# A change to a kernel

A Trainium2 kernel in raw Bass. Each change is traced through the code before it is run; then its result is given, and at the end why.

## The inputs

From the reference program:

~~~python
D_MODEL = 1024
BATCH = 1
SEQ = 256
DEPTH = 1
MIX_WIDTH = D_MODEL
MLA_WIDTH = MIX_WIDTH // 2
RET_WIDTH = MIX_WIDTH - MLA_WIDTH
MLA_HEADS = 4
MLA_NOPE_DIM = 128
MLA_ROPE_DIM = 64
MLA_QK_DIM = MLA_NOPE_DIM + MLA_ROPE_DIM
MLA_V_DIM = MLA_WIDTH // MLA_HEADS
MLA_Q_RANK = 256
MLA_KV_RANK = 128
Q_BLOCK = 128
RET_HEADS = 4
RET_HEAD_DIM = RET_WIDTH // RET_HEADS
RET_CHUNK = 128
MEM_TOKENS = 256
CROSS_HEADS = 4
CROSS_HEAD_DIM = D_MODEL // CROSS_HEADS
N_GROUPS = 4
EXPERTS_PER_GROUP = 8
N_EXPERTS = N_GROUPS * EXPERTS_PER_GROUP
TOP_K = 2
EXPERT_FF = 256
ROPE_BASE = 10000.0
EPS = 1e-6
NEG_INF = -1e30
IN_SPLITS = (MLA_Q_RANK, MLA_KV_RANK, MLA_ROPE_DIM, RET_WIDTH, RET_WIDTH, RET_WIDTH, RET_WIDTH)
IN_COLS = sum(IN_SPLITS)
D_RNN = D_MODEL
RG_HEADS = 4
RG_BLOCK = D_RNN // RG_HEADS
RG_C = 8.0
CONV4_WIDTH = 4
D_CONV = D_MODEL
CONV3_WIDTH = 3
D_FF = ((8 * D_MODEL + 3 * 256 - 1) // (3 * 256)) * 256
PLE_DIM = 256
W_IN = sum(IN_SPLITS_2)
def setup_inputs(seed=0):
    out = dict(first_inputs(seed))
    for name, value in second_inputs(seed + 1).items():
        if name != "x":
            out[name + "_2"] = value
    return out
def setup_inputs(seed=0):
    import zlib
    import numpy as np
    out = dict(_drawn_inputs(seed))
    spreads = {}
    factors = {'mla_q_norm_g': 7.698,
     'mla_kv_norm_g': 8.0,
     'mla_q_qk_g': 8.0,
     'mla_k_qk_g': 8.0,
     'ret_gn_g': 12.741,
     'cross_norm_g': 8.0,
     'mem_norm_g': 4.609,
     'cross_q_qk_g': 4.7,
     'cross_k_qk_g': 5.085,
     'b_rg_r_2': 200.0,
     'b_rg_i_2': 200.0,
     'g_ple_2': 200.0,
     'moe_norm_g': 8.0,
     'router_b_group': 8.0,
     'router_b_expert': 8.0,
     'g_mix_2': 8.0,
     'conv4_b_2': 64.0,
     'w_rg_r_2': 64.0,
     'w_rg_i_2': 38.0,
     'lru_lambda_2': 50.064,
     'g_ffn_2': 47.667,
     'p_2': 8.0,
     'conv4_w_2': 8.0,
     'w_ple_gate_2': 8.0,
     'w_ple_2': 8.0}
    for name, (base, spread) in spreads.items():
        noise = np.random.default_rng([zlib.crc32(name.encode()), seed]).standard_normal(out[name].shape)
        drawn = base * np.exp(spread * noise) if base else spread * noise
        out[name] = __import__('jax').numpy.asarray(drawn.astype(out[name].dtype))
    for name, factor in factors.items():
        out[name] = (out[name] * factor).astype(out[name].dtype)
    return out
~~~

## The kernel

This version passes the check below. Parts that the changes do not touch are left out, as marked.

~~~python
from contextlib import ExitStack
import numpy as np
import concourse.bass as bass
from concourse import mybir
F32 = mybir.dt.float32
F32R = mybir.dt.float32r
I32 = mybir.dt.int32
ALU = mybir.AluOpType
ACT = mybir.ActivationFunctionType
AX = mybir.AxisListType.X
P = 128
D = 1024
# ... lines 13 to 15 left out
SLOT = 2048
RING = 3
HEADS = 4
NOPE, ROPE, QK = 128, 64, 192
CROSS = 256
GROUPS, PER_GROUP = 4, 8
EXPERTS = GROUPS * PER_GROUP
# ... lines 23 to 59 left out
def program(nc, a, out, ctx):
    def sb(name, shape, dt=F32):
        return ctx.enter_context(nc.sbuf_tensor(name, shape, dt))
    sems = {}
    def sem(name):
        if name not in sems:
            sems[name] = ctx.enter_context(nc.semaphore(name))
        return sems[name]
    bank = [ctx.enter_context(nc.psum_tensor(f"bank{b}", [P, 512], F32)) for b in range(8)]
    stage = sb("stage", [P, RING, SLOT])
    w_hi = sb("w_hi", [P, RING, SLOT], F32R)
# ... lines 71 to 76 stand in the diff
    aT_lo = sb("aT_lo", [P, 2, 2 * P], F32R)
    cT_hi = sb("cT_hi", [P, 3, 2 * P], F32R)
    cT_lo = sb("cT_lo", [P, 3, 2 * P], F32R)
# ... lines 80 to 95 left out
    r_bias = sb("r_bias", [P, GROUPS + EXPERTS])
    CHOICES = GROUPS + EXPERTS
# ... lines 98 to 112 left out
    head_sums, head_inv, head_rstd = (sb(n, [P, 16]) for n in ("head_sums", "head_inv", "head_rstd"))
# ... lines 114 to 118 left out
    logits = sb("logits", [P, T, GROUPS + EXPERTS])
    diffs = sb("diffs", [P, T, GROUPS + PER_GROUP])
    exps = sb("exps", [P, T, GROUPS + PER_GROUP])
    route = sb("route", [P, 9, T * EXPERTS])
    lam_t = sb("lam_t", [P, 6, KD])
    half = sb("half", [P, 1])
# ... lines 125 to 131 left out
    arena = attention_memory.enter_context(nc.sbuf_tensor("arena", [P, arena_words], F32))
# ... lines 133 to 164 left out
    qk_r = [xs[:, :, 256 * w:256 * w + 256].rearrange("p t (h d) -> p t h d", h=HEADS) for w in (0, 1)]
    attention_memory.close()
    recurrent_memory = ExitStack()
    def rb(name, shape, dt=F32):
        return recurrent_memory.enter_context(nc.sbuf_tensor(name, shape, dt))
# ... lines 170 to 180 left out
    def eb(name, shape, dt=F32):
        return expert_memory.enter_context(nc.sbuf_tensor(name, shape, dt))
# ... lines 183 to 193 left out
    slot_gates = eb("slot_gates", [P, EXPERTS])
# ... lines 195 to 201 left out
    before = []
# ... lines 203 to 219 left out
    U_MOE = len(before)
    U_HEADS = U_MOE + 3 * EXPERTS
# ... lines 222 to 234 left out
        last += [columns(a["w_ple_gate_2"][0], 512 * c, 512, h) for h in range(2)]
    def cols_of(u):
# ... lines 237 to 246 stand in the diff
            self.hi_ready, self.lo_ready = sem(prefix + "w_hi_ready"), sem(prefix + "w_lo_ready")
            self.half_ready, self.unit_done = sem(prefix + "w_half_ready"), sem(prefix + "unit_done")
# ... lines 249 to 277 stand in the diff
                + ["cq", "ckv", "rq0", "rq1", "rk0", "rk1", "rs0", "rs1", "rs2", "ro0", "ro1"]
                + [f"{w}{n}" for w in ("qn", "qr", "kn", "kr") for n in (0, 1)]
# ... lines 280 to 282 left out
                + [f"catc{n}" for n in range(4)] + [f"moe{n}" for n in range(4)] + ["router", "logits", "rank"]
# ... lines 284 to 295 left out
    def product(eng, name):
        b, g = where[name]
        eng.wait_ge(filled[b - 4], g + 1)
        return bank[b]
# ... lines 300 to 312 left out
    small_loads += [
# ... lines 314 to 323 left out
        (r_bias[:, GROUPS:], a["router_b_expert"].to_broadcast([P, EXPERTS])),
# ... lines 325 to 327 left out
    for n, g in enumerate(("mla_q_qk_g", "mla_k_qk_g")):
        small_loads.append((nope_g[:, n:n + 1], a[g][0, 0:NOPE].rearrange("(p k) -> p k", k=1)))
        small_loads.append((rope_g[:, n], a[g][:, NOPE:QK].to_broadcast([P, ROPE])))
# ... lines 331 to 345 left out
    NORMS = ("mem", "attn", "crossq", "moe", "mix", "ffn", "ple", "final")
    TURNED = ("mem", "attn", "cat", "crossq", "catc", "moe", "mix", "ffn", "ple")
    def high_ready(eng, name, n):
        eng.wait_ge(sem("xT_hi"), 4 * TURNED.index(name) + n)
    def copy_half(eng, name, j, dst, scale):
        b = product(eng, name)
        return nc.scalar.activation(dst, b[:, 256 * j:256 * j + 256], ACT.Copy, scale=scale)
# ... lines 353 to 379 left out
    def routing(dve, then):
        tt, ts, stt = nc.vector.tensor_tensor, nc.vector.tensor_scalar, nc.vector.scalar_tensor_tensor
# ... lines 382 to 389 left out
        def first_of_largest(dst, src, best, n, signal=None):
# ... lines 391 to 409 left out
        then(tt(diffs[:, :, 0:GROUPS], g_logit, over(best, GROUPS), ALU.subtract))
        then(tt(biased, g_logit, r_bias[:, 0:GROUPS].unsqueeze(1).to_broadcast([P, T, GROUPS]), ALU.add))
        first_of_largest(group_hot, biased, best, GROUPS, "group_chosen")
        frees(nc.vector.tensor_copy(rank[:].rearrange("p t g -> p (t g)"), product(dve, "rank")[:, 0:(T + 1) * GROUPS]), "rank")
# ... lines 414 to 423 left out
        tt(diffs[:, :, GROUPS:], mine, over(best, PER_GROUP), ALU.subtract).then_inc(sem("route_diffs"), 1)
# ... lines 425 to 457 left out
    def _(sp):
        for t in range(T):
            sp.dma_start(xs[:, t], a["mem"][0, P * t:P * t + P]).then_inc(sem(f"mem_loaded{t}"), 16)
        load_unit(sp, *before[0], 0)
        load_unit(sp, *before[1], 1)
# ... lines 463 to 485 stand in the diff
            sp.wait_ge(lo_ready, U_HEADS)
            def of_group(w):
                return lambda e: w(first_expert + e)
            swiglu_loads(of_group(gate_w), of_group(up_w), of_group(down_w), 0, PER_GROUP, over)
            sp.wait_ge(over.lo_ready, PER_TURN)
        w_in2 = a["w_in_2"][0].rearrange("(p k) n -> p k n", k=KD)
        rg = [a[w][0].rearrange("h (k p) n -> h p k n", k=2) for w in ("w_rg_r_2", "w_rg_i_2")]
        with sp.Fori(0, HEADS) as h:
            for j, group in enumerate(HEAD_GROUPS):
                if group is None:
                    src = rg[j != RG_R][bass.ds(h, 1)].rearrange("h p k n -> p (h k) n")
                    load_unit(sp, src, 512, U_HEADS + j, UNITS_HEAD, h)
                else:
                    load_unit(sp, w_in2[:, :, bass.ds(h * 256 + group * D, 256)], 2048, U_HEADS + j, UNITS_HEAD, h)
        for n, unit in enumerate(middle):
            load_unit(sp, *unit, U_OUT2 + n)
        gu2 = a["w_gate_up_2"][0].rearrange("(p k) n -> p k n", k=KD)
        down2 = a["w_down_2"][0].rearrange("(c p k) n -> c p (k n)", k=2, p=P)
        swiglu_loads(lambda c: gu2[:, :, bass.ds(c * FF, FF)], lambda c: gu2[:, :, bass.ds(c * FF + D_FF, FF)],
                     lambda c: down2[bass.ds(c, 1)].rearrange("c p n -> p (c n)"), U_FFN, STEPS_FFN)
        for n, unit in enumerate(last):
            load_unit(sp, *unit, U_PLE + n)
        for n in range(4):
            t, at = n // 2, slice(512 * (n % 2), 512 * (n % 2) + 512)
            sp.wait_ge(sem("result"), n + 1)
            sp.dma_start(out[0].rearrange("(t p) d -> p t d", p=P)[:, t, at], embed[:, t, at]).then_inc(sem("stored"), 16)
        sp.wait_ge(sem("stored"), 16 * 4)
    @block.gpsimd
    def _(pool):
        nc.gpsimd.memset(eps_col[:], 1.0)
        nc.gpsimd.memset(half[:], 0.5).then_inc(sem("half_set"), 1)
        pool.wait_ge(sem("mem_loaded1"), 16)
        for dst, src in small_loads:
# ... lines 519 to 525 left out
    def _(act):
        for dst, src in first_loads:
# ... lines 528 to 538 left out
        def root(dst, src, inverse_ready, n=1):
            act.wait_ge(sem(inverse_ready), n)
            return nc.scalar.activation(dst, src, ACT.Sqrt)
# ... lines 542 to 547 left out
        def roots(name):
            n = NORMS.index(name) + 1
            root(rstd[:], inverse[:], "norm_inverse", n).then_inc(sem("norm_rstd"), 1)
            act.wait_ge(sem("norm_rstd"), n)
# ... lines 552 to 555 left out
        def high_parts(name, gain):
            for n in range(4):
                b = product(act, f"{name}{n}")
                if gain is None:
                    ins = nc.scalar.activation(xT_hi[:, 2 * n:2 * n + 2].rearrange("p k t -> p (k t)"), b[:, :], ACT.Copy)
                else:
                    for j in range(2):
                        k = 2 * n + j
                        ins = nc.scalar.activation(xT_hi[:, k], b[:, 256 * j:256 * j + 256], ACT.Copy, scale=norm_g[:, gain, k:k + 1])
                ins.then_inc(sem("xT_hi"), 1)
        def norm(src, ready, name, gain):
            squares(src, xs, ready)
            high_parts(name, gain)
            roots(name)
        def head_squares(src_of, n, width, name, junk):
            for m in range(n):
                to = junk[:, width * (m % 8):width * (m % 8) + width]
# ... lines 573 to 579 stand in the diff
            src = b[0:rows, 0:n]
            if len(dst.shape) == 3:
                src = src.rearrange("p (k n) -> p k n", k=dst.shape[1])
            return nc.scalar.activation(dst, src, ACT.Copy, **kw)
        act.wait_ge(sem("half_set"), 1)
        warm_up(ACT.Sqrt)
        squares(xs, k_cross, [("mem_loaded0", 16)])
# ... lines 587 to 591 left out
        def tables():
# ... lines 593 to 602 left out
            nc.scalar.activation(r_hi[:], r_w[:], ACT.Copy).then_inc(sem("router_hi"), 1)
        for c in range(2):
            splits_to(2 * c + 4)
            act.wait_ge(unit_done, 2 * c + 2)
            for t in range(T):
                ins = nc.scalar.activation(k_cross[:, t, 512 * c:512 * c + 512], pair(C_K + c)[t][:, :], ACT.Copy,
                                           scale=rstd[:, t:t + 1])
            ins.then_inc(chunk_freed[(C_K + c) % 2], 1)
# ... lines 611 to 617 stand in the diff
            for t in range(T):
                ins = nc.scalar.activation(v_cross[:, t, 512 * c:512 * c + 512], pair(C_V + c)[t][:, :], ACT.Copy,
                                           scale=rstd[:, t:t + 1])
            ins.then_inc(chunk_freed[(C_V + c) % 2], 1)
            if c == 0:
# ... lines 623 to 627 left out
                squares(x, xs, [("x_loaded", 16)])
# ... lines 629 to 634 left out
        for t in range(T):
            ins = nc.scalar.activation(latent[:, t], pair(C_LAT)[t][:, 0:448], ACT.Copy, scale=rstd[:, t:t + 1])
# ... lines 637 to 644 left out
        root(lat_rstd[:], lat_inv[:], "lat_inverse").then_inc(sem("lat_rstd"), 1)
        def wide_copy(c, u, dst, name=None):
            act.wait_ge(unit_done, u + 1)
            for t in range(T):
                ins = nc.scalar.activation(dst[:, t], pair(c)[t][:, :], ACT.Copy, scale=rstd[:, t:t + 1])
# ... lines 650 to 662 left out
        for c in range(2):
            for t in range(T):
                ins = nc.scalar.activation(q_mla[:, t, 2 * c:2 * c + 2].rearrange("p h d -> p (h d)"),
                                           pair(C_UQ + c)[t][:, 0:384], ACT.Copy)
# ... lines 667 to 673 left out
        for c in range(2):
            for t in range(T):
                src = pair(C_UKV + c)[t][:, :].rearrange("p (h w d) -> p h w d", h=2, w=2)
                nc.scalar.activation(k_mla[:, t, 2 * c:2 * c + 2, 0:NOPE], src[:, :, 0], ACT.Copy)
                ins = nc.scalar.activation(v_mla[:, t, 2 * c:2 * c + 2], src[:, :, 1], ACT.Copy)
            ins.then_inc(chunk_freed[(C_UKV + c) % 2], 1)
        chunk_read(act, C_UKV)
# ... lines 681 to 687 stand in the diff
                name = "qk"[w] + "nr"[positions] + str(n)
                if positions:
# ... lines 690 to 694 left out
        root(gn_rstd[:], gn_inv[:], "gn_inverse").then_inc(sem("gn_rstd"), 1)
        act.wait_ge(sem("norm_half"), NORMS.index("attn") + 1)
# ... lines 697 to 712 left out
        for c in range(2):
            splits_to(U_CQ + 2 * c + 4)
            wide_copy(C_CQ + c, U_CQ + 2 * c + 1, q_cross[:, :, 512 * c:512 * c + 512])
            chunk_read(act, C_CQ + c)
            for t in range(T):
# ... lines 718 to 729 stand in the diff
            act.wait_ge(sem("cross_top"), n + 1)
            b = bank[where[f"cs{n}"][0]]
# ... lines 732 to 739 left out
        splits_to(U_MOE + 2)
        norm(x, [("x_cross", 2)], "moe", MOE_G)
        for t in range(T):
            nc.scalar.activation(xs_hi[:, t], x[:, t], ACT.Copy, scale=rstd[:, t:t + 1]).then_inc(sem("xs_hi"), 1)
        frees(nc.scalar.activation(logitsT, product(act, "router")[0:CHOICES, 0:T * P], ACT.Copy), "router")
        b = product(act, "logits")
        for t in range(T):
            ins = nc.scalar.activation(logits[:, t], b[:, CHOICES * t:CHOICES * t + CHOICES], ACT.Copy, scale=rstd[:, t:t + 1])
# ... lines 748 to 750 left out
        def swiglu(name, base, steps, scale_of):
# ... lines 752 to 755 left out
            def high(e):
                act.wait_ge(sem(name + "_turned"), e + 1)
                nc.scalar.activation(aT_hi[:].rearrange("p k t -> p (k t)"), bank[6][:, :], ACT.Copy).then_inc(sem(name + "_aT_hi"), 1)
            def step(i, first=False):
                if not first:
                    split_hi(act, SLOT, base + 1, 3, i)
                split_hi(act, SLOT, base + 2, 3, i)
                tanhs(i)
                split_hi(act, SLOT, base + 3, 3, i)
                high(i)
            step(0, first=True)
            with act.Fori(1, steps - 1) as i:
                step(i)
            split_hi(act, SLOT, base + 1 + 3 * (steps - 1))
            split_hi(act, SLOT, base + 3 * steps - 1)
            tanhs(steps - 1)
            high(steps - 1)
        def experts(name, st, base, groups, before_sums=None):
            for k in range(KD):
                act.wait_ge(sem(name + "_gathered"), k + 1)
                gain = norm_g[:, MOE_G, k:k + 1]
                ins = nc.scalar.activation(xg_hi[:, k], part_bank(k)[:, 0:P], ACT.Copy, scale=gain)
                if groups > 1:
                    ins = nc.scalar.activation(later_hi[:, k], part_bank(k)[:, P:P * groups], ACT.Copy, scale=gain)
                ins.then_inc(sem(name + "_xg_hi"), 1)
            act.wait_ge(sem(name + "_gates"), 1)
            nc.scalar.activation(slot_gates[:, 0:PER_GROUP * groups], bank[7][:, 0:PER_GROUP * groups],
                                 ACT.Copy).then_inc(sem(name + "_slot_gates"), 1)
            def tanh_high(g, j, next_up):
                act.wait_ge(st.unit_done, g * PER_TURN + (up_unit(base, j) + 1))
                nc.scalar.activation(silu_t[:, 0], bank[6][:, 0:FF], ACT.Tanh, scale=0.5).then_inc(sem(name + "_tanh"), 1)
                if j == LAST and next_up:
                    nc.scalar.activation(xg_hi[:], later_hi[:, :, bass.ds(g * P, P)].bitcast(F32),
                                         ACT.Copy).then_inc(sem(name + "_moved"), 1)
                if next_up:
                    split_hi(act, SLOT, up_unit(base, j + 1), PER_TURN, g, st)
                act.wait_ge(sem(name + "_turned"), eighths(g, j + 1))
                nc.scalar.activation(flat3(aT_hi[:])[:, 0:FF], bank[7][:, 0:FF], ACT.Copy).then_inc(sem(name + "_aT_hi"), 1)
            def sums(g, done):
                act.wait_ge(st.unit_done, done)
                for c in range(2):
                    nc.scalar.activation(y_hi[:, c], bank[4 + c][:, :], ACT.Copy).then_inc(sem(name + "_y_hi"), 1)
            def step(g, j):
                if j:
                    split_hi(act, SLOT, up_unit(base, j) + 1, PER_TURN, g, st)
                split_hi(act, SLOT, gate_unit(base, j + 1), PER_TURN, g, st)
                tanh_high(g, j, True)
                if j == 0:
                    for n in range((groups + 1) // 2):
                        act.wait_ge(sem(name + "_sel_turned"), n + 1)
                        w = min(groups, 2)
                        nc.scalar.activation(token_of[:, 2 * n:2 * n + w].rearrange("p g t -> p (g t)"), bank[2 + n][:, 0:256 * w],
                                             ACT.Copy).then_inc(sem(name + "_banks_free"), 1)
                if j == 4:
                    act.wait_ge(sem(name + "_banks_free"), (groups + 1) // 2)
                    nc.scalar.activation(token_now[:], token_of[:, bass.ds(g, 1)].rearrange("p g t -> p (g t)").bitcast(F32),
                                         ACT.Copy).then_inc(sem(name + "_token_now"), 1)
                if j == PER_GROUP:
                    sums(g, g * PER_TURN + (up_unit(base, j) + 2))
# ... lines 815 to 839 left out
        nc.scalar.activation(xs[:, 0], x[:, 0], ACT.Copy, scale=rstd[:, 0:1]).then_inc(sem("mix_scaled"), 1)
        high_parts("mix", MIX_G)
        with act.Fori(0, HEADS) as h:
# ... lines 843 to 850 left out
            nc.scalar.activation(xpad[:, :, 3:259], blocks(bank[0]), ACT.Copy).then_inc(sem("rx_copied"), 1)
            unit(X_CONV)
            act.wait_ge(sem("conv4_done"), h + 1)
            nc.scalar.activation(rx_hi[:], rx[:].rearrange("p f t -> p (f t)"), ACT.Copy).then_inc(sem("rx_hi"), 1)
            done(GELU)
            nc.scalar.activation(y_sq[:], bank[1][:, :], ACT.Square)
            nc.scalar.activation(y_in[:], bank[1][:, :], ACT.Copy).then_inc(sem("y_copied"), 1)
# ... lines 858 to 861 left out
            nc.scalar.activation(c_in[:], bank[2][:, :], ACT.Copy).then_inc(sem("c_copied"), 1)
# ... lines 863 to 887 left out
            nc.scalar.activation(flat3(mT_hi[:])[:, bass.ds(h * 512, 512)], merged[:], ACT.Copy, scale=0.5).then_inc(sem("mT_hi"), 1)
# ... lines 889 to 891 left out
        act.wait_ge(sem("norm_half"), NORMS.index("ffn") + 1)
# ... lines 893 to 897 left out
        act.wait_ge(sem("norm_half"), NORMS.index("ple") + 1)
        act.wait_ge(unit_done, U_PLE + 1)
        for c in range(2):
            for t in range(T):
                ins = nc.scalar.activation(embed[:, t, 512 * c:512 * c + 512], pair(C_PLE + c)[t][:, :], ACT.Copy)
# ... lines 903 to 909 left out
        stats(x, xs, [("x_ple", 3)], "final")
    @block.vector
    def _(dve):
# ... lines 913 to 922 left out
        tt, ts, stt = nc.vector.tensor_tensor, nc.vector.tensor_scalar, nc.vector.scalar_tensor_tensor
        def inverse_of(dst, src, width, ready, n, signal):
            dve.wait_ge(sem(ready), n)
            then(ts(dst, src, 1.0 / width, EPS, ALU.mult, ALU.add))
            nc.vector.reciprocal(dst, dst).then_inc(sem(signal), 1)
        def low_half(name, j, lo, hi, gain):
            b = bank[where[name][0]]
            return stt(lo, b[:, 256 * j:256 * j + 256], gain, hi.bitcast(F32), ALU.mult, ALU.subtract)
        def low_parts(name, gain):
            for n in range(4):
                high_ready(dve, name, n + 1)
                b = bank[where[f"{name}{n}"][0]]
                if gain is None:
                    ins = tt(flat3(xT_lo[:, 2 * n:2 * n + 2]), b[:, :], flat3(xT_hi[:, 2 * n:2 * n + 2]).bitcast(F32), ALU.subtract)
# ... lines 937 to 941 left out
        def stats(src, junk, ready, name):
# ... lines 943 to 945 left out
            inverse_of(inverse[:], sums[:], D, "norm_sums", NORMS.index(name) + 1, "norm_inverse")
        def halves(name):
            dve.wait_ge(sem("norm_rstd"), NORMS.index(name) + 1)
            ts(half_rstd[:], rstd[:], 0.5, None, ALU.mult).then_inc(sem("norm_half"), 1)
        def norm(ready, name, gain):
            stats(x, xs, ready, name)
            low_parts(name, gain)
            halves(name)
        def rope(src, dst, lo, hi, ta, tb):
# ... lines 955 to 961 left out
            tt(dst[:, :, :, 0:n], dst[:, :, :, 0:n], ta, ALU.subtract)
# ... lines 963 to 966 left out
        stats(xs, k_cross, [("mem_loaded1", 16)], "mem")
        dve.wait_ge(sem("first_loaded"), 16 * len(first_loads))
        splits_to(1)
        low_parts("mem", MEM_G)
# ... lines 971 to 978 stand in the diff
        ins.then_inc(sem("kc_scaled"), 1)
        dve.wait_ge(sem("constants_loaded"), 16 * len(small_loads))
# ... lines 981 to 985 left out
        then(ts(angle[:, 3], angle[:, 3], MAGIC, None, ALU.subtract))
# ... lines 987 to 992 left out
        stats(x, xs, [("x_loaded", 16)], "attn")
# ... lines 994 to 1023 left out
        nc.vector.tensor_copy(k_mla[:, :, :, NOPE:QK], latent[:, :, 384:448].unsqueeze(2).to_broadcast([P, T, HEADS, ROPE]))\
            .then_inc(sem("k_pe_placed"), 1)
        splits_to(U_RG + 2)
        for n in range(2):
            b = product(dve, f"rs{n}")
            frees(tt(r_s0[:, 2 * n:2 * n + 2], b[:, :].rearrange("p (h q) -> p h q", h=2), decay[:, 2 * n:2 * n + 2], ALU.mult), f"rs{n}")
        b = product(dve, "rs2")
# ... lines 1031 to 1033 left out
        gained = heads4(flat3(hidden[:]), ROPE)
        for w, v in enumerate((q_mla, k_mla)):
            gain = rope_g[:, w].unsqueeze(1).unsqueeze(1).to_broadcast([P, T, HEADS, ROPE])
# ... lines 1037 to 1044 stand in the diff
        tt(qk_r[1], qk_r[1], k_rstd.to_broadcast([P, T, HEADS, ROPE]), ALU.mult).then_inc(sem("qk_turned"), 1)
        for t in range(T):
            b = product(dve, f"ro{t}")
# ... lines 1048 to 1056 left out
        for t in range(T):
            b = bank[where[f"ro{t}"][0]]
            for h in range(HEADS):
                m = 4 * t + h
                ins = ts(xs[:, t, 512 + 128 * h:640 + 128 * h], b[:, 128 * h:128 * h + 128], gn_mv[:, m, 0:1],
                         gn_rstd[:, m:m + 1], ALU.subtract, ALU.mult)
            frees(ins, f"ro{t}")
        been_read(dve, "ro1")
        for t in range(T):
            stt(xs[:, t, 512:1024], xs[:, t, 512:1024], half_rstd[:, t:t + 1], gn_g[:], ALU.mult, ALU.mult).then_inc(sem("gn_gained"), 1)
# ... lines 1067 to 1071 left out
        for t in range(T):
            tt(xs[:, t, 512:1024], xs[:, t, 512:1024], r_gate[:, t], ALU.mult).then_inc(sem("cat_scaled"), 1)
        splits_to(U_OUT + 2)
        for n in range(3):
            b, at = product(dve, f"s{n}"), 0 if n == 0 else 2 + 2 * n
# ... lines 1077 to 1086 left out
        for t in range(T):
            b = product(dve, f"o{t}")
            ins = tt(xs[:, t, 0:512].rearrange("p (h d) -> p h d", h=HEADS), b[:, :].rearrange("p (h d) -> p h d", h=HEADS),
# ... lines 1090 to 1100 left out
        splits_to(U_CQ + 2)
        add_chunk(1, C_OUT, U_OUT, "x_attn")
        norm([("x_attn", 2)], "crossq", CROSS_G)
# ... lines 1104 to 1116 stand in the diff
            then(nc.vector.tensor_reduce(top[:, 2 * n:2 * n + 2], b[:, :].rearrange("p (h k) -> p h k", h=2), AX, ALU.max))
            stt(neg_top[:, 2 * n:2 * n + 2], top[:, 2 * n:2 * n + 2], -1.0, q_scale[:, 2 * n:2 * n + 2],
                ALU.mult, ALU.mult).then_inc(sem("cross_top"), 1)
# ... lines 1120 to 1122 left out
        for n in range(4):
            t, pair_of = n // 2, n % 2
            b = product(dve, f"co{n}")
            ins = tt(xs[:, t, 512 * pair_of:512 * pair_of + 512].rearrange("p (h d) -> p h d", h=2),
                     b[:, :].rearrange("p (h d) -> p h d", h=2),
                     exp_inv[:, 2 * n:2 * n + 2].unsqueeze(2).to_broadcast([P, 2, CROSS]), ALU.mult)
            frees(ins, f"co{n}")
        low_parts("catc", None)
        splits_to(U_MOE + 1)
# ... lines 1132 to 1147 left out
        splits_to(U_MOE + 2)
        add_chunk(1, C_CO, U_CO, "x_cross")
        norm([("x_cross", 2)], "moe", MOE_G)
        for t in range(T):
            dve.wait_ge(sem("xs_hi"), t + 1)
            stt(xs_lo[:, t], x[:, t], rstd[:, t:t + 1], xs_hi[:, t].bitcast(F32), ALU.mult, ALU.subtract).then_inc(sem("xs_lo"), 1)
        routing(dve, then)
        def swiglu(name, base, steps, gate_of):
            def hiddens(e):
# ... lines 1157 to 1159 left out
                for t in range(T):
                    dve.wait_ge(sem(name + "_silu"), e * 2 + (t + 1))
                    stt(hidden[:, t], bank[4 + t][:, FF:2 * FF], gate_of(t, e), silu_g[:, t], ALU.mult, ALU.mult)\
                        .then_inc(sem(name + "_hidden"), 1)
            def low(e):
                dve.wait_ge(sem(name + "_aT_hi"), e + 1)
                tt(flat3(aT_lo[:]), bank[6][:, :], flat3(aT_hi[:]).bitcast(F32), ALU.subtract).then_inc(sem(name + "_aT_lo"), 1)
            def step(i, first=False):
                if not first:
                    split_lo(dve, SLOT, base + 1, 3, i)
                split_lo(dve, SLOT, base + 2, 3, i)
                hiddens(i)
                split_lo(dve, SLOT, base + 3, 3, i)
                low(i)
            step(0, first=True)
            with dve.Fori(1, steps - 1) as i:
                step(i)
            split_lo(dve, SLOT, base + 1 + 3 * (steps - 1))
            hiddens(steps - 1)
            split_lo(dve, SLOT, base + 3 * steps - 1)
            low(steps - 1)
# ... lines 1181 to 1185 left out
        def experts(name, st, base, groups, signal, before_sums=None):
            for k in range(KD):
                dve.wait_ge(sem(name + "_xg_hi"), k + 1)
                gain = norm_g[:, MOE_G, k:k + 1]
                ins = stt(xg_lo[:, k], part_bank(k)[:, 0:P], gain, xg_hi[:, k].bitcast(F32), ALU.mult, ALU.subtract)
                if groups > 1:
                    ins = stt(later_lo[:, k], part_bank(k)[:, P:P * groups], gain, later_hi[:, k].bitcast(F32),
                              ALU.mult, ALU.subtract)
                ins.then_inc(sem(name + "_xg_lo"), 1)
            dve.wait_ge(sem(name + "_slot_gates"), 1)
            def hidden_low(g, j, next_up, last_down_unit=None):
# ... lines 1197 to 1209 left out
                tt(flat3(aT_lo[:])[:, 0:FF], bank[7][:, 0:FF], flat3(aT_hi[:])[:, 0:FF].bitcast(F32),
                   ALU.subtract).then_inc(sem(name + "_aT_lo"), 1)
            def sums(g):
                for c in range(2):
                    dve.wait_ge(sem(name + "_y_hi"), g * 2 + (c + 1))
                    tt(y_lo[:, c], bank[4 + c][:, :], y_hi[:, c].bitcast(F32), ALU.subtract).then_inc(sem(name + "_y_lo"), 1)
# ... lines 1216 to 1221 left out
            def step(g, j):
                if j:
                    split_lo(dve, SLOT, up_unit(base, j) + 1, PER_TURN, g, st)
                split_lo(dve, SLOT, gate_unit(base, j + 1), PER_TURN, g, st)
                hidden_low(g, j, True)
                if j == PER_GROUP:
                    sums(g)
                if j == PER_GROUP + 1:
                    add(g)
# ... lines 1231 to 1245 left out
        experts("moe", main, U_MOE, GROUPS, "x_moe", early_head_splits)
        with dve.If(over_flag[0] > 0):
# ... lines 1248 to 1253 left out
            ts(over_n[:], over_n[:], float(P), None, ALU.subtract).then_inc(sem("over_chain"), 1)
# ... lines 1255 to 1257 left out
            for u in range(2):
                split_lo(dve, SLOT, u, st=over)
# ... lines 1260 to 1262 left out
        stats(x, xs, [("x_moe", 4)], "mix")
        halves("mix")
        ts(xs[:, 1], x[:, 1], rstd[:, 1:2], None, ALU.mult).then_inc(sem("mix_scaled"), 1)
        split_lo(dve, SLOT, U_HEADS + 1)
# ... lines 1267 to 1270 left out
        with dve.Fori(0, HEADS) as h:
# ... lines 1272 to 1276 left out
            def unit(j):
                split_lo(dve, 512 if j in (RG_R, RG_I) else SLOT, U_HEADS + j, UNITS_HEAD, h)
# ... lines 1279 to 1293 left out
            tt(rx_lo[:], rx[:].rearrange("p f t -> p (f t)"), rx_hi[:].bitcast(F32), ALU.subtract).then_inc(sem("rx_lo"), 1)
# ... lines 1295 to 1318 left out
            link(nc.vector.reciprocal(q_inv[:], q_inv[:]))
            ts(decay_a[:], q_inv[:], 2.0, -1.0, ALU.mult, ALU.add)
# ... lines 1321 to 1327 stand in the diff
            link(tt(q_inv[:], root_tau[:].rearrange("p f t -> p (f t)"), q_inv[:], ALU.mult))
            link(tt(u_in[:], u_in[:], q_inv[:], ALU.mult))
# ... lines 1330 to 1334 left out
            split_lo(dve, SLOT, U_HEADS + 9, UNITS_HEAD, h)
            dve.wait_ge(sem("gr_tanh"), h + 1)
            stt(y_in[:], gr_tanh[:], 1.0, y_in[:], ALU.add, ALU.mult)
            split_lo(dve, SLOT, U_HEADS + 10, UNITS_HEAD, h)
            dve.wait_ge(sem("gc_tanh"), h + 1)
            link(stt(y_conv, gc_tanh[:], 1.0, y_conv, ALU.add, ALU.mult))
            stt(merged[:], y_in[:], 0.5, y_conv, ALU.mult, ALU.add).then_inc(sem("merged"), 1)
            dve.wait_ge(sem("mT_hi"), h + 1)
            stt(flat3(mT_lo[:])[:, bass.ds(h * 512, 512)], merged[:], 0.5,
                flat3(mT_hi[:])[:, bass.ds(h * 512, 512)].bitcast(F32), ALU.mult, ALU.subtract).then_inc(sem("mT_lo"), 1)
# ... lines 1345 to 1351 left out
        dve.wait_ge(sem("norm_half"), NORMS.index("ffn") + 1)
# ... lines 1353 to 1358 left out
        frees(tt(flat3(aT_lo[:]), bank[where["pT"][0]][:, :], flat3(aT_hi[:]).bitcast(F32), ALU.subtract), "pT")
# ... lines 1360 to 1367 left out
        stats(x, xs, [("x_ple", 4)], "final")
        dve.wait_ge(sem("norm_rstd"), len(NORMS))
# ... lines 1370 to 1375 left out
    def _(pe):
# ... lines 1377 to 1386 left out
        def wide_unit(u, c, h, cols, th, tl, xt=None):
            s = u % RING
            pe.wait_ge(lo_ready, u + 1)
            for k in range(4):
                if xt is not None and k % 2 == 0:
                    been_read(pe, f"{xt}{2 * h + k // 2}")
                for t in range(T):
                    kk, at = 4 * h + k, cols * k
                    ins = three(pair(c)[t][:, 0:cols], th[:, kk, P * t:P * t + P], tl[:, kk, P * t:P * t + P],
                                w_hi[:, s, at:at + cols], w_lo[:, s, at:at + cols], start=kk == 0, stop=kk == KD - 1)
            ins.then_inc(unit_done, 1)
        def wide(c, u, cols=512, xt=None, th=xT_hi, tl=xT_lo, free=True):
            if free:
                chunk_free(c)
            for h in range(2):
                wide_unit(u + h, c, h, cols, th, tl, xt)
# ... lines 1403 to 1447 left out
        pe.wait_ge(lo_ready, U_UQ + 1)
# ... lines 1449 to 1461 left out
        pe.wait_ge(lo_ready, U_UKV + 1)
# ... lines 1463 to 1605 left out
        def experts(name, st, base, groups):
# ... lines 1607 to 1621 left out
            def columns_of(which, u0, g, first=False):
                pe.wait_ge(st.lo_ready, g * PER_TURN + (u0 + 1))
# ... lines 1624 to 1630 left out
            def down(g, j, u0):
                pe.wait_ge(st.lo_ready, g * PER_TURN + (u0 + 1) if u0 != last_down(base, groups) else u0 + 1)
# ... lines 1633 to 1662 left out
            def step(g, j):
                gate_up(g, j)
                if j == PER_GROUP + 1:
                    bring_back(g)
                if j:
                    down(g, j - 1, up_unit(base, j) + 1)
                turn_hidden(g, j)
                if j == 0:
                    for n in range(groups):
                        for t in range(T):
                            at = 256 * (n % 2) + P * t
                            ins = transpose(bank[2 + n // 2][:, at:at + P], slot_of[:, t, P * n:P * n + P].bitcast(F32))
                        if n % 2 or groups == 1:
                            ins.then_inc(sem(name + "_sel_turned"), 1)
# ... lines 1677 to 1687 left out
        def swiglu(name, base, steps):
            def columns_of(which, u0, per, i):
# ... lines 1690 to 1693 left out
                pe.wait_ge(lo_ready, count(u0 + 1, per, i))
# ... lines 1695 to 1702 left out
            def down(e, u0, per, i, first=False, last_step=False):
                pe.wait_ge(lo_ready, count(u0 + 1, per, i))
# ... lines 1705 to 1724 left out
            def step(i, first=False):
                pe.wait_ge(sem(name + "_hidden"), i * 2)
                columns_of(0, base - 1, 3, i)
                columns_of(1, base, 3, i)
                down(i - 1, base + 1, 3, i, first=first)
                turn_hidden(i)
# ... lines 1731 to 1738 left out
        with pe.Fori(0, HEADS) as h:
            def features(j, b):
                pe.wait_ge(lo_ready, h * UNITS_HEAD + (U_HEADS + j + 1))
# ... lines 1742 to 1750 left out
            def block_diagonal(j, b):
                pe.wait_ge(lo_ready, h * UNITS_HEAD + (U_HEADS + j + 1))
# ... lines 1753 to 1786 left out
        pe.wait_ge(lo_ready, U_PLE + 1)
# ... lines 1788 to 1821 left out
~~~

## The check

Each version is built for the chip and then run in the instruction-level simulator with its race detector on. The run must end, and the outputs must be finite and agree with the reference within bounds. A version can fail by a data race, a semaphore race, a deadlock, NaN or inf, wrong values, a read of memory that it has not written, or a refusal by the build. The simulator fills memory that was never written with NaN and refuses most reads of bytes that still belong to an earlier tile. The race detector takes semaphore waits and drains, with what follows from them, as order. Queue order serves between TensorE's matmuls and transposes, except in the row-tile case below; on another engine it does not order a compute instruction's write after an earlier compute instruction's read, whatever the distance. It also counts as data races, when nothing orders them, two engines on one PSUM bank and 32-partition quadrant, reads included; two matmuls from different row tiles of one tiling mode into one bank and quadrant; and two Pool instructions in which different Q7 cores both read or both write the same 16 partitions, the cores being counted from each operand's start partition. A wait on an engine's compute instruction covers its earlier compute instructions. Most reads of SBUF or PSUM bytes last written under another tensor's name are refused, padding included.

## Change 1, to the kernel above

~~~diff
--- before.py
+++ after.py
@@ -71,6 +71,8 @@
     w_lo = sb("w_lo", [P, RING, SLOT], F32R)
     x = sb("x", [P, T, D])
     xs = sb("xs", [P, T, D])
+    with nc.sbuf_tensor("ahead_of_ring", [P, 2, SLOT], F32) as ahead_of_ring:
+        pass
     xT_hi = sb("xT_hi", [P, KD, 2 * P], F32R)
     xT_lo = sb("xT_lo", [P, KD, 2 * P], F32R)
     aT_hi = sb("aT_hi", [P, 2, 2 * P], F32R)
@@ -237,10 +239,19 @@
         if u < U_MOE:
             return before[u][1]
         return 2048
+    ahead = {U_MOE + 3: xs[:].rearrange("p t d -> p (t d)"),
+             U_MOE + 4: ahead_of_ring[:, 0], U_MOE + 5: ahead_of_ring[:, 1]}
+    def raw(st, u0):
+        if st is main and u0 in ahead:
+            return ahead[u0]
+        return stage[:, u0 % RING]
     def count(u0, per=0, i=0):
         return i * per + u0 if per else u0
-    def slot_uses(u0, per=0, i=0):
-        return i * (16 * per // RING) + 16 * (u0 // RING + 1) if per else 16 * (u0 // RING + 1)
+    def slot_uses(u0, per=0, i=0, st=None):
+        uses = u0 // RING + 1
+        if st is main and u0 > max(ahead):
+            uses -= 1
+        return i * (16 * per // RING) + 16 * uses if per else 16 * uses
     class Stream:
         def __init__(self, prefix):
             self.landed = [sem(f"{prefix}weights_landed{s}") for s in range(RING)]
@@ -249,29 +260,36 @@
     main, over = Stream(""), Stream("over_")
     hi_ready, lo_ready, unit_done = main.hi_ready, main.lo_ready, main.unit_done
     def load_unit(sp, src, cols, u0, per=0, i=0, st=main):
+        if st is main and u0 in ahead:
+            sp.dma_start(raw(st, u0)[:, 0:cols], src).then_inc(sem(f"ahead_landed{u0 - min(ahead)}"), 16)
+            return
+        back = 2 * RING if st is main and u0 - RING in ahead else RING
         if u0 >= RING or per:
-            sp.wait_ge(st.hi_ready, count(u0 - RING + 1, per, i))
-            sp.wait_ge(st.lo_ready, count(u0 - RING + 1, per, i))
+            sp.wait_ge(st.hi_ready, count(u0 - back + 1, per, i))
+            sp.wait_ge(st.lo_ready, count(u0 - back + 1, per, i))
         s = u0 % RING
         dst = stage[:, s, 0:cols]
         if len(src.shape) == 3:
             dst = dst.rearrange("p (k n) -> p k n", k=src.shape[1])
         sp.dma_start(dst, src).then_inc(st.landed[s], 16)
     def split_hi(act, cols, u0, per=0, i=0, st=main):
-        s = u0 % RING
-        act.wait_ge(st.landed[s], slot_uses(u0, per, i))
+        s, src = u0 % RING, raw(st, u0)
+        if st is main and u0 in ahead:
+            act.wait_ge(sem(f"ahead_landed{u0 - min(ahead)}"), 16)
+        else:
+            act.wait_ge(st.landed[s], slot_uses(u0, per, i, st))
         if u0 >= RING:
             act.wait_ge(st.unit_done, count(u0 - RING + 1, per, i))
         half = cols // 2
-        nc.scalar.activation(w_hi[:, s, 0:half], stage[:, s, 0:half], ACT.Copy).then_inc(st.half_ready, 1)
-        nc.scalar.activation(w_hi[:, s, half:cols], stage[:, s, half:cols], ACT.Copy).then_inc(st.hi_ready, 1)
+        nc.scalar.activation(w_hi[:, s, 0:half], src[:, 0:half], ACT.Copy).then_inc(st.half_ready, 1)
+        nc.scalar.activation(w_hi[:, s, half:cols], src[:, half:cols], ACT.Copy).then_inc(st.hi_ready, 1)
     def split_lo(dve, cols, u0, per=0, i=0, st=main):
-        s = u0 % RING
+        s, src = u0 % RING, raw(st, u0)
         half = cols // 2
         dve.wait_ge(st.half_ready, count(u0 + 1, per, i))
-        nc.vector.tensor_tensor(w_lo[:, s, 0:half], stage[:, s, 0:half], w_hi[:, s, 0:half].bitcast(F32), ALU.subtract)
+        nc.vector.tensor_tensor(w_lo[:, s, 0:half], src[:, 0:half], w_hi[:, s, 0:half].bitcast(F32), ALU.subtract)
         dve.wait_ge(st.hi_ready, count(u0 + 1, per, i))
-        nc.vector.tensor_tensor(w_lo[:, s, half:cols], stage[:, s, half:cols], w_hi[:, s, half:cols].bitcast(F32),
+        nc.vector.tensor_tensor(w_lo[:, s, half:cols], src[:, half:cols], w_hi[:, s, half:cols].bitcast(F32),
                                 ALU.subtract).then_inc(st.lo_ready, 1)
     products = ([f"mem{n}" for n in range(4)] + ["vec"] + [f"kc{n}" for n in range(4)]
                 + [f"attn{n}" for n in range(4)]
@@ -463,23 +481,28 @@
         sp.dma_start(x[:], a["x"][0].rearrange("(t p) d -> p t d", p=P)).then_inc(sem("x_loaded"), 16)
         for u in range(2, U_MOE):
             load_unit(sp, *before[u], u)
-        def swiglu_loads(gate_of, up_of, down_of, base, steps, st=main):
+        def swiglu_loads(gate_of, up_of, down_of, base, steps, st=main, wait_ahead=False):
             def step(i, per=3):
                 n = 0 if per else 3 * i
                 load_unit(sp, gate_of(i + 1), 2048, base + n + 2, per, i, st)
+                if wait_ahead and not per and i == 0:
+                    sp.wait_ge(sem("norm_rstd"), NORMS.index("moe") + 1)
                 load_unit(sp, up_of(i + 1), 2048, base + n + 3, per, i, st)
+                if wait_ahead and not per and i == 0:
+                    product(sp, "router")
                 load_unit(sp, down_of(i), 2048, base + n + 4, per, i, st)
             load_unit(sp, gate_of(0), 2048, base, st=st)
             load_unit(sp, up_of(0), 2048, base + 1, st=st)
-            step(0, per=0)
-            with sp.Fori(1, steps - 1) as i:
+            for i in range(3):
+                step(i, per=0)
+            with sp.Fori(3, steps - 1) as i:
                 step(i)
             load_unit(sp, down_of(steps - 1), 2048, base + 3 * steps - 1, st=st)
         def expert(w, k):
             rows = a[w][0].rearrange("e (p k) n -> e p (k n)", k=k)
             return lambda e: rows[bass.ds(e, 1)].rearrange("e p n -> p (e n)")
         gate_w, up_w, down_w = expert("expert_w_gate", KD), expert("expert_w_up", KD), expert("expert_w_down", 2)
-        swiglu_loads(gate_w, up_w, down_w, U_MOE, EXPERTS)
+        swiglu_loads(gate_w, up_w, down_w, U_MOE, EXPERTS, wait_ahead=True)
         with sp.If(overflow(sp) > 0):
             first_expert = sp.value_load(over_i[0:1, 1:2], min_val=0, max_val=EXPERTS - PER_GROUP)
             sp.wait_ge(hi_ready, U_HEADS)
@@ -573,7 +596,7 @@
                 ins = nc.scalar.activation(to, src_of(m), ACT.Square, accum_out=head_sums[:, m:m + 1])
                 if m == 7 and n > 8:
                     then(ins)
-            ins.then_inc(sem(name + "_sums"), 1)
+            ins.then_inc(sem("heads_sums"), 1)
         def copy_to(dst, name, rows=P, **kw):
             b = product(act, name)
             n = int(np.prod(dst.shape[1:]))
@@ -611,7 +634,7 @@
         chunk_read(act, C_K)
         chunk_read(act, C_K + 1)
         head_squares(lambda m: k_cross[:, m // 4, 256 * (m % 4):256 * (m % 4) + 256], 8, 256, "kc", flat3(xs[:]))
-        root(head_rstd[:, 0:8], head_inv[:, 0:8], "kc_inverse").then_inc(sem("kc_rstd"), 1)
+        root(head_rstd[:, 0:8], head_inv[:, 0:8], "heads_inverse", 1).then_inc(sem("heads_rstd"), 1)
         for c in range(2):
             splits_to(2 * c + 8)
             act.wait_ge(unit_done, 2 * c + 6)
@@ -681,7 +704,7 @@
         chunk_read(act, C_UKV + 1)
         act.wait_ge(sem("k_pe_placed"), 1)
         head_squares(lambda m: (q_mla if m < 8 else k_mla)[:, m // 4 % 2, m % 4], 16, QK, "qk", turned[:, 2048:])
-        root(head_rstd[:], head_inv[:], "qk_inverse").then_inc(sem("qk_rstd"), 1)
+        root(head_rstd[:], head_inv[:], "heads_inverse", 2).then_inc(sem("heads_rstd"), 1)
         splits_to(U_OUT + 2)
         def turned_copies(w, dst, positions=False):
             for n in range(2):
@@ -718,12 +741,12 @@
                 for h in (2 * c, 2 * c + 1):
                     ins = nc.scalar.activation(xs[:, t, 256 * h:256 * h + 256], q_cross[:, t, 256 * h:256 * h + 256], ACT.Square,
                                                accum_out=head_sums[:, 4 * t + h:4 * t + h + 1])
-        ins.then_inc(sem("qc_sums"), 1)
+        ins.then_inc(sem("heads_sums"), 1)
         for n in (0, 2):
             for j in range(2):
                 ins = copy_half(act, f"qc{n}", j, q_crossT[:, 2 * n + j], cqk_g[:, 0, j:j + 1])
             frees(ins, f"qc{n}")
-        root(head_rstd[:, 0:8], head_inv[:, 0:8], "qc_inverse").then_inc(sem("qc_rstd"), 1)
+        root(head_rstd[:, 0:8], head_inv[:, 0:8], "heads_inverse", 3).then_inc(sem("heads_rstd"), 1)
         warm_up(ACT.Exp)
         for n in range(4):
             t, pair_of = n // 2, n % 2
@@ -971,8 +994,8 @@
         halves("mem")
         splits_to(2)
         splits_to(6)
-        inverse_of(head_inv[:, 0:8], head_sums[:, 0:8], CROSS, "kc_sums", 1, "kc_inverse")
-        dve.wait_ge(sem("kc_rstd"), 1)
+        inverse_of(head_inv[:, 0:8], head_sums[:, 0:8], CROSS, "heads_sums", 1, "heads_inverse")
+        dve.wait_ge(sem("heads_rstd"), 1)
         for m in range(8):
             part_ = k_cross[:, m // 4, 256 * (m % 4):256 * (m % 4) + 256]
             ins = ts(part_, part_, head_rstd[:, m:m + 1], None, ALU.mult)
@@ -1037,8 +1060,8 @@
             then(tt(gained, v[:, :, :, NOPE:QK], gain, ALU.mult))
             rope(gained, qk_r[w], 0, 32, heads4(tmp_a[:, 0:256], 32), heads4(tmp_b[:, 0:256], 32)).then_inc(sem("qk_turned"), 1)
             dve.wait_ge(sem("qk_turned"), w + 1)
-        inverse_of(head_inv[:], head_sums[:], QK, "qk_sums", 1, "qk_inverse")
-        dve.wait_ge(sem("qk_rstd"), 1)
+        inverse_of(head_inv[:], head_sums[:], QK, "heads_sums", 2, "heads_inverse")
+        dve.wait_ge(sem("heads_rstd"), 2)
         ts(q_scale[:], head_rstd[:, 0:8], QK ** -0.5, None, ALU.mult)
         k_rstd = head_rstd[:, 8:16].rearrange("p (t h) -> p t h", t=T).unsqueeze(3)
         tt(k_mla[:, :, :, 0:NOPE], k_mla[:, :, :, 0:NOPE], k_rstd.to_broadcast([P, T, HEADS, NOPE]), ALU.mult)
@@ -1104,13 +1127,13 @@
         dve.wait_ge(sem("router_hi"), 1)
         tt(r_lo[:], r_w[:], r_hi[:].bitcast(F32), ALU.subtract).then_inc(sem("router_lo"), 1)
         splits_to(U_CQ + 6)
-        inverse_of(head_inv[:, 0:8], head_sums[:, 0:8], CROSS, "qc_sums", 1, "qc_inverse")
+        inverse_of(head_inv[:, 0:8], head_sums[:, 0:8], CROSS, "heads_sums", 3, "heads_inverse")
         for n in (1, 3):
             b = product(dve, f"qc{n}")
             for j in range(2):
                 ins = ts(q_crossT[:, 2 * n + j], b[:, 256 * j:256 * j + 256], cqk_g[:, 0, j:j + 1], None, ALU.mult)
             frees(ins, f"qc{n}")
-        dve.wait_ge(sem("qc_rstd"), 1)
+        dve.wait_ge(sem("heads_rstd"), 3)
         then(ts(q_scale[:], head_rstd[:, 0:8], CROSS ** -0.5, None, ALU.mult))
         for n in range(4):
             b = product(dve, f"cs{n}")
@@ -1321,7 +1344,7 @@
             unit(G_C)
             done(B_CONV)
             y_conv = conv3[:].rearrange("p f t -> p (f t)")
-            tt(y_conv, bank[4][:, :], y_conv, ALU.mult).then_inc(sem("b_read"), 1)
+            tt(y_conv, bank[4][:, :], y_conv, ALU.mult)
             dve.wait_ge(sem("i_tanh"), h * 2 + 2)
             stt(u_in[:], i_tanh[:].rearrange("p f t -> p (f t)"), 1.0, rx[:].rearrange("p f t -> p (f t)"), ALU.add, ALU.mult)
             dve.wait_ge(sem("root_tau"), h + 1)
~~~

### Trace

1. The hunks in order.
- `ahead_of_ring`, [P, 2, 2048] F32 (16 KiB per partition), is opened and closed at once, and `xT_hi` and `xT_lo` (8 KiB each) are allocated next.
- `ahead` maps units U_MOE+3, +4 and +5 to `xs` and the two halves of `ahead_of_ring`. `raw` picks the source. `slot_uses` drops one use after U_MOE+5.
- `load_unit`, `split_hi` and `split_lo` follow `ahead`. New semaphores are `ahead_landed0..2`.
- `swiglu_loads` gets three static steps, `Fori(3, steps - 1)`, and two SP waits (`norm_rstd`, `router`).
- The kc, qk and qc semaphores merge into `heads_sums`, `heads_inverse` and `heads_rstd`. The `b_read` increment goes.

2. Aliasing of `ahead_of_ring`. Its 16 KiB are released before `xT_hi` and `xT_lo` (2048 words each) are taken, so it most likely shares their bytes. Does a DMA overwrite live `xT`? U_MOE+4 is loaded only after `product(sp, "router")`. The router product is what `logitsT` copies, and its matmuls consume the moe `xT`; those matmul lines are left out. `logits` and `rank` come from other banks, and the expert path uses `xg_hi`. The next printed `xT_hi` write is `high_parts("mix", MIX_G)`. Reads of the loaded bytes use the name `ahead_of_ring`, so the name rule holds on the first use.

3. `xs` for U_MOE+3. SP waits `norm_rstd` at the moe index + 1. ACT's `roots` follows its `squares(src, xs, ready)`, and `norm_inverse` comes after DVE's part of `stats`. Both junk writes are therefore covered by the time `norm_rstd` rises. The catc readers of `xs` precede `x_cross`, which the norm waits for. The first load closes.

4. Can the new SP waits block the work they depend on? All of `before`, plus U_MOE, +1 and +2, are issued ahead of the first wait. U_MOE+2 needs hi_ready >= U_MOE only. `splits_to(U_MOE + 2)` needs units U_MOE and U_MOE+1, already issued. No cycle appears here.

5. Consumer side: can a looped split carry an `ahead` key? From the load order, gate(j) = base+3j-1, up(j) = base+3j and down(j) = base+3j+4.
- ACT `step(g, 0)` splits base+2 and base+3.
- `step(g, 1)` splits base+4, +5 and +6.
- `step(g, 2)` starts at base+7.

The branches for j == PER_GROUP and j == PER_GROUP + 1 suggest a group loop over j = 2..9, though its lines are left out. Under that reading the looped keys begin at base+7 and only the g = 0 prologue meets `ahead`. The slot count agrees: units +3..+5 skip each slot once, and every later unit subtracts one.

6. Producer side, static trips. With `n = 0 if per else 3 * i`:
- i = 0: U_MOE+2, +3 (`xs`), +4 (`ahead_of_ring[:, 0]`).
- i = 1: +5 (`ahead_of_ring[:, 1]`), then +6 and +7 with `back` = 6, so +6 waits hi_ready >= U_MOE+1.
- i = 2: +8 with `back` = 6, then +9 and +10 with `back` = 3.

These agree with `slot_uses`.

7. Producer side, `with sp.Fori(3, steps - 1) as i: step(i)`. Here per = 3, so n = 0, and the keys passed are base+2, base+3 and base+4 on every trip; i enters only through `count`. Does the `ahead` test exclude them? `if st is main and u0 in ahead:` looks at u0 alone, not at per or i. With base = U_MOE and st = main, U_MOE+3 and U_MOE+4 are keys. So for i = 3 the up matrix of expert 4 (true unit U_MOE+12) goes to `xs`, and down(3) (true unit U_MOE+13) goes to `ahead_of_ring[:, 0]`. The branch returns before any wait and increments `ahead_landed0` and `ahead_landed1` instead of `landed`.

8. Trip i = 3. The gate load, key U_MOE+2, has `back` = 3 and waits hi_ready and lo_ready >= 9 + U_MOE = U_MOE+9. By then ACT and DVE have split U_MOE+3 and +4, so this trip's writes into `xs` and `ahead_of_ring[:, 0]` come after those reads. No race yet.

9. Trip i = 4. The gate waits hi_ready and lo_ready >= U_MOE+12, meaning U_MOE+11 is split. That unit was loaded by trip 3's gate into `stage`, so this is reachable: ACT's step 3 splits U_MOE+10 and +11 before it asks for +12. SP then issues a second DMA into `xs` and a second into `ahead_of_ring[:, 0]`, again with no wait. Does anything order them after trip 3's DMAs to the same bytes? The only waits on `ahead_landed0` and `ahead_landed1` are for 16, met by the first loads. The U_MOE+11 DMA behind hi_ready was issued before trip 3's `xs` DMA, so it does not cover it. The Trainium skill's DMA page says two DMAs through one queue are unordered in their writes, and only the completion semaphore orders them. This is an unordered write against write.

10. Afterwards. ACT's split of U_MOE+12 waits on `landed[U_MOE % 3]` for a DMA that went to `xs`, so the count never arrives. hi_ready stops at U_MOE+12. Trip i = 5 waits hi_ready >= U_MOE+15 for ever, so a hang also follows on every schedule, one SP trip after the two overlapping DMAs are issued.

11. Remaining hunks. `heads_sums` and `heads_rstd` are raised by ACT and `heads_inverse` by DVE, reaching 1, 2 and 3 in program order, each consumed before the next. FFN and `over` never hit `ahead` keys; STEPS_FFN is 2816/256 = 11 if FF is 256, leaving a non-empty loop. No printed line waits on `b_read`; lines are left out there, so nothing is claimed. The expert DMA source is 2-D, [P, 2048], and fits `raw(st, u0)[:, 0:cols]`.

12. Weighing. The loop's keys collide with `ahead` on every trip. Two consequences are certain: unordered DMA writes into `xs` and `ahead_of_ring` at i = 4, then a stall of ACT at U_MOE+12 and of SP at i = 5. The overlapping DMAs are issued before SP's final wait, so the race detector should meet them before the hang is declared. The forecast is a data race first, with deadlock as the close alternative.

Verdict before the run: it fails with a data race (chance of passing: 3 in 100).

### Result

The version failed with a data race.

~~~text
RaceCondition: Single-core race (core 0)
WRITE(xs) without proper synchronization with prior op WRITE(xs) that updates ahead_landed0 to 32, but this WRITE only waited on ahead_landed0 >= 16. Both are SDMA packets (numbered per (queue, engine) ring, over the whole run, in the order their producers registered them): prior is packets on HWDGE queue of SP (qSPDynamicHW) engines 0,1,2,3,4,5,6,7,8,9,10,11,12,13,14,15 (#47 on engine 0); current is packets on HWDGE queue of SP (qSPDynamicHW) engines 0,1,2,3,4,5,6,7,8,9,10,11,12,13,14,15 (#50 on engine 0): same ring (engine 0), but no packet from #47 up to (not including) #50 carries DMB or W [cut]
Prior Instruction I-192 :  SP DMACopy out=[dt.float32@xs_set:[[2048, 128], [1, 2048]], R64[SP_bcreg0_lo:SP_bcreg0_hi]] in=[dt.float32@in_expert_w_up_dram_set:R[SP_tmp_189][[2048, 128], [1, 2048]], R64[SP_bcreg0_lo:SP_bcreg0_hi]] queue=qSPDynamicHW mode=Copy oob_is_err=True cce_op=AluOpType.bypass single_packet=False ant_dge_precooked=True  update:S[ahead_landed0]+=16
Current Instruction I-192 :  SP DMACopy out=[dt.float32@xs_set:[[2048, 128], [1, 2048]], R64[SP_bcreg0_lo:SP_bcreg0_hi]] in=[dt.float32@in_expert_w_up_dram_set:R[SP_tmp_189][[2048, 128], [1, 2048]], R64[SP_bcreg0_lo:SP_bcreg0_hi]] queue=qSPDynamicHW mode=Copy oob_is_err=True cce_op=AluOpType.bypass single_packet=False ant_dge_precooked=True  update:S[ahead_landed0]+=16
~~~

## Trying a fix

Steps 7 to 9 found it: the keys U_MOE+3 and U_MOE+4 recur in `Fori(3, steps - 1)`. The first load raises `ahead_landed0` to 16; the prior write, trip 3, raises it to 32; the current write, trip 4, is covered only for 16. The repair must confine `ahead` to static loads.

~~~diff
--- before.py
+++ after.py
@@ -261,5 +261,5 @@
     hi_ready, lo_ready, unit_done = main.hi_ready, main.lo_ready, main.unit_done
     def load_unit(sp, src, cols, u0, per=0, i=0, st=main):
-        if st is main and u0 in ahead:
+        if st is main and u0 in ahead and not per:
             sp.dma_start(raw(st, u0)[:, 0:cols], src).then_inc(sem(f"ahead_landed{u0 - min(ahead)}"), 16)
             return
~~~

Looped loads now go to `stage`, wait for the split three units back and raise `landed`, so the count that `slot_uses` expects arrives. Units +3, +4 and +5 stay static with `per` 0. The split side must not take this guard, since its prologue passes `PER_TURN`. What remains is hidden behind the old stop: a looped split key in `ahead`, the reuse of the `xT` bytes, or an unprinted waiter on `b_read`. None is indicated by printed lines. Chance of passing: 85 in 100.

The patched version passed the check.

The pass confirms the cause: looped loads return to the ring with its waits and `landed` increments. This cures the fault and gives up nothing, since the three early loads stay. That the split side "must not take this guard" rests on left-out prologue calls. Dropping `b_read` and merging the semaphores were not tested alone, and the patched version was not run on a chip.

## Why change 1 failed

The deciding rule is the Trainium skill's, on its DMA page: a place in the queue does not order the writes of two DMAs; a wait on the full completion count does. Before the change every looped load took the ring path, whose `hi_ready` and `lo_ready` waits held it until the slot's last unit had been split. A chip would be harmed: beyond the unordered writes, ACT's split of U_MOE+12 waits for a `landed` count that by the printed loads never comes (not run).

The trace in hindsight. The forecast was right. Step 9 decided it, on the key collision found in step 7.

Step 4 is false in "needs hi_ready >= U_MOE only": `load_unit` waits for `lo_ready` at U_MOE as well; its finding stands. Step 5's formulas are false at the ends: the printed loads put gate(0) at base, up(0) at base+1 and the last down at base + 3 * steps - 1; the units that the step goes on to use are right. Its loop range rested on left-out lines, as did step 2's "come from other banks", and step 2's sharing of bytes was a likelihood. Step 9 miscounts in "a second DMA into `xs` and a second into `ahead_of_ring[:, 0]`": trip 4's are the second from the loop but the third weight loads into each, after the static loads and trip 3's, which for `xs` agrees with the 32 that the message gives the prior write; its finding stands.

The result settles the `xs` pair. The `ahead_of_ring` pair and the hang of step 10 were not seen in a run; the same added condition removes both, and the patched version has neither. Its pass also bears out, in the simulator, that steps 2 to 4 were right to close their doubts.

To carry over. When a special case is keyed on a unit number, check every runtime loop that passes the same base number on each trip with the trip count held apart, and check that the special branch still has the waits and the semaphore that its repeats need.
